# A change to a kernel

A Trainium2 kernel in raw Bass. Each change is traced through the code before it is run; then its result is given, and at the end why.

## The inputs

From the reference program:

~~~python
D_MODEL = 1024
BATCH = 1
SEQ = 512
DEPTH = 1
MEM_LEN = 256
ATT_W = D_MODEL // 2
ATT_HD = 64
ATT_HEADS = ATT_W // ATT_HD
DILATED = ((128, 1), (512, 4), (2048, 16))
BLK = 128
ML_W = D_MODEL // 2
ML_HEADS = 4
ML_HD = ML_W // ML_HEADS
CHUNK = 128
CONV_K = 4
MIX_W = ATT_W + ML_W
SPLITS = [ATT_W, 2 * ATT_W, 3 * ATT_W, 3 * ATT_W + 2 * ML_W, 3 * ATT_W + 3 * ML_W, 3 * ATT_W + 4 * ML_W]
W_IN = 3 * ATT_W + 4 * ML_W + 2 * ML_HEADS
XA_HEADS = 4
XA_HD = D_MODEL // XA_HEADS
D_FF = ((8 * D_MODEL // 3 + 255) // 256) * 256
REL_BUCKETS = 32
REL_MAX_DIST = 2048
ALPHA = (2 * DEPTH) ** 0.25
BETA = (8 * DEPTH) ** -0.25
LN_EPS = 1e-5
NEG = -1e30
kernel_name = 'hymba_dilated_mlstm_macaron_deepnorm'
_drawn_inputs = setup_inputs
def setup_inputs(seed: int = 0) -> dict:
    key = jax.random.key(seed)
    ks = jax.random.split(key, 20)
    f32 = jnp.float32
    nrm = lambda k, shape, scale: jax.random.normal(k, shape, f32) * scale
    return {
        'x': nrm(ks[0], (BATCH, SEQ, D_MODEL), 1.0),
        'mem': nrm(ks[1], (BATCH, MEM_LEN, D_MODEL), 1.0),
        'rel_bias': nrm(ks[2], (REL_BUCKETS, ATT_HEADS), 0.1),
        'ln_g': 1.0 + nrm(ks[3], (DEPTH, 4, D_MODEL), 0.02),
        'ln_b': nrm(ks[4], (DEPTH, 4, D_MODEL), 0.02),
        'ffn_w_gate': nrm(ks[5], (DEPTH, 2, D_MODEL, D_FF), D_MODEL ** -0.5),
        'ffn_w_up': nrm(ks[6], (DEPTH, 2, D_MODEL, D_FF), D_MODEL ** -0.5),
        'ffn_w_down': nrm(ks[7], (DEPTH, 2, D_FF, D_MODEL), BETA * D_FF ** -0.5),
        'w_in': nrm(ks[8], (DEPTH, D_MODEL, W_IN), D_MODEL ** -0.5),
        'conv_w': nrm(ks[9], (DEPTH, CONV_K, 2 * ML_W), CONV_K ** -0.5),
        'conv_b': nrm(ks[10], (DEPTH, 2 * ML_W), 0.02),
        'ig_bias': nrm(ks[11], (DEPTH, ML_HEADS), 0.1),
        'fg_bias': jnp.linspace(3.0, 6.0, ML_HEADS, dtype=f32)[None] + nrm(ks[12], (DEPTH, ML_HEADS), 0.1),
        'ml_norm_g': 1.0 + nrm(ks[13], (DEPTH, ML_W), 0.02),
        'w_out': nrm(ks[14], (DEPTH, MIX_W, D_MODEL), BETA * MIX_W ** -0.5),
        'xq_w': nrm(ks[15], (DEPTH, D_MODEL, D_MODEL), D_MODEL ** -0.5),
        'xkv_w': nrm(ks[16], (DEPTH, D_MODEL, 2 * D_MODEL), D_MODEL ** -0.5),
        'xo_w': nrm(ks[17], (DEPTH, D_MODEL, D_MODEL), BETA * D_MODEL ** -0.5),
    }
def setup_inputs(seed=0):
    import zlib
    import numpy as np
    out = dict(_drawn_inputs(seed))
    spreads = {}
    factors = {'rel_bias': 8.0, 'conv_b': 8.0, 'ig_bias': 8.0, 'ml_norm_g': 8.0}
    for name, (base, spread) in spreads.items():
        noise = np.random.default_rng([zlib.crc32(name.encode()), seed]).standard_normal(out[name].shape)
        drawn = base * np.exp(spread * noise) if base else spread * noise
        out[name] = __import__('jax').numpy.asarray(drawn.astype(out[name].dtype))
    for name, factor in factors.items():
        out[name] = (out[name] * factor).astype(out[name].dtype)
    return out
~~~

## The kernel

This version passes the check below. Parts that the changes do not touch are left out, as marked.

~~~python
import math
from contextlib import ExitStack
import concourse.bass as bass
from concourse import mybir
F32 = mybir.dt.float32
F32R = mybir.dt.float32r
ALU = mybir.AluOpType
ACT = mybir.ActivationFunctionType
AXX = mybir.AxisListType.X
P = 128
LN_EPS = 1e-5
MAX_F32 = 3.4e38
ALPHA = 2 ** 0.25
RAW = 3
# ... lines 15 to 20 stand in the diff
def lin(const, per, i):
    return const if i is None else const + i * per
class Steps:
    def __init__(self, eng, sem):
        self.eng, self.sem, self.base, self.k = eng, sem, 0, 0
    def inc(self, ins):
        self.k += 1
        ins.then_inc(self.sem, 1)
    def link(self, ins):
        self.inc(ins)
        self.eng.wait_ge(self.sem, self.base + self.k)
    def enter(self, i, per):
        self.outer = self.base + self.k
        self.base, self.k = self.outer + i * per, 0
    def leave(self, rounds, per):
        assert self.k == per, (self.k, per)
        self.base, self.k = self.outer + rounds * per, 0
def macaron_layer(nc, x, mem_cols, ln_g, ln_b, units, gate_cols, ig_bias, fg_bias, ml_g,
                  bias_by_key, lnm, conv_cols, g_rows, out):
    S, D = x.shape[1], x.shape[2]
    KT = D // P
    NB = S // P
    MB = mem_cols.shape[2] // P
    FT = FFN_TILES
    AH = bias_by_key.shape[0]
    AW = D // 2
# ... lines 47 to 49 left out
    MW = D // 2
    XH = 4
    XSCALE = (D // XH) ** -0.5
# ... lines 53 to 56 left out
    assert (S, D, MB, MW // MH, KT, HD, CK) == (512, 1024, 2, P, 8, 64, 4)
    assert FT % 3 == 1 and (FT - TAIL) % SPL == 0 and SPL == 2 * RAW
# ... lines 59 to 67 left out
    U_WO = U_XK + KT
    U_XV = U_WO + KT
    U_XQ = U_XV + KT
    U_XO = U_XQ + KT
# ... lines 72 to 78 left out
    DOWN = [(U_F1 + 2 * FT, FT, 0), (U_WO, KT, FT), (U_XO, KT, FT + KT), (U_F2 + 2 * FT, FT, FT + 2 * KT)]
# ... lines 80 to 90 left out
    with ctx:
        KB = 1024
# ... lines 93 to 98 left out
        def sb(name, shape, dt=F32):
            n = 4
            for s in shape[1:]:
                n *= s
            t = at(name, shape, cursor[0], dt)
            cursor[0] += -(-n // 32) * 32
            assert cursor[0] <= start + size, "SBUF is full"
            return t
        xn = sb("xn", [P, NB, D])
        whi = [sb(f"whi{s}", [P, D], F32R) for s in range(SPL)]
        wlo = [sb(f"wlo{s}", [P, D], F32R) for s in range(SPL)]
        raw = [sb(f"raw{s}", [P, D]) for s in range(RAW)]
        ident = sb("ident", [P, P])
        mlg = sb("mlg", [P, MW])
        gbias = sb("gbias", [MH, 2])
        lnm_sb = sb("lnm_sb", [P, S])
        ccol = sb("ccol", [P, CK * KT + KT])
        nmax = sb("nmax", [P, NA])
        rsum = sb("rsum", [P, NA])
        rinv = sb("rinv", [P, NA])
        acol = sb("acol", [P, NB, MH])
        emin = sb("emin", [P, NB, MH])
        den = sb("den", [P, NB])
        hst = sb("hst", [P, NB, 6])
        hmv = sb("hmv", [P, MH, NB, 2])
        hrs = sb("hrs", [P, MH, NB])
# ... lines 125 to 130 stand in the diff
        gb_at = cursor[0]
        gb = at("gb", [P, 2, D], gb_at)
        craw = [at(f"craw{s}", [P, S + CK - 1], gb_at + s * 2080) for s in range(2)]
        cy = [at(f"cy{s}", [P, S], gb_at + 4160 + s * 2048) for s in range(2)]
        cursor[0] += 4160 + 4096
        hs_at = cursor[0]
        ar_at = hs_at + 24 * KB
        hhi = [at(f"hhi{s}", [P, S], hs_at + s * 4 * KB, F32R) for s in range(SPL)]
# ... lines 139 to 185 left out
        vmh = at("vmh", [P, MB, D], ar + 72 * KB, F32R)
        vml = at("vml", [P, MB, D], hs_at + 16 * KB, F32R)
        qxh = [at(f"qxh{s}", [P, S], ar + (80 + 2 * s) * KB, F32R) for s in range(4)]
        qxl = [at(f"qxl{s}", [P, S], ar + (40 + 2 * s) * KB, F32R) for s in range(4)]
        squares = [at(f"squares{n}", [P, D], ar + (64 if n < 2 else 32) * KB) for n in range(4)]
        centered = [at(f"centered{n}", [P, D], ar + (68 if n < 2 else 36) * KB) for n in range(4)]
        cursor[0] += 185 * KB // 2
        assert cursor[0] <= start + size, (cursor[0], start + size)
        ps = [ctx.enter_context(nc.psum_tensor(f"ps{b}", [P, 512], F32)) for b in range(8)]
        def sem(name):
            return ctx.enter_context(nc.semaphore(name))
# ... lines 197 to 203 left out
        gb_in = sem("gb_in")
# ... lines 205 to 207 left out
        pool_step = sem("pool_step")
        hi_done = sem("hi_done")
        lo_done = sem("lo_done")
        unit_used = sem("unit_used")
# ... lines 212 to 214 left out
        wg_done = sem("wg_done")
        eg_ready = sem("eg_ready")
        h_done = sem("h_done")
        grp_done = sem("grp_done")
        acc_done = sem("acc_done")
        mean_done = sem("mean_done")
# ... lines 221 to 226 stand in the diff
        first_lo_done = sem("first_lo_done")
        pj_ev = sem("pj_ev")
        head_hi_done = sem("head_hi_done")
        head_lo_done = sem("head_lo_done")
        kl_zeroed = sem("kl_zeroed")
        grow_ready = sem("grow_ready")
# ... lines 233 to 286 left out
        v_step = sem("v_step")
# ... lines 288 to 297 left out
        def _(sp):
# ... lines 299 to 303 left out
            sp.dma_start(raw[0][:, 0:S], units[0][:, 0:S]).then_inc(first_x_in, 16)
            sp.dma_start(raw[0][:, S:], units[0][:, S:]).then_inc(raw_in[0], 16)
            for c in range(1, SPL):
                load(c)
            with sp.Fori(1, U_END // SPL) as i:
                for c in range(SPL):
# ... lines 310 to 316 stand in the diff
        @block.gpsimd
        def _(pool):
            nc.gpsimd.memset(ident[:, :], 0.0).then_inc(pool_step, 1)
            pool.wait_ge(pool_step, 1)
            nc.gpsimd.affine_select(out=ident[:, :], in_=ident[:, :], compare_op=ALU.not_equal, fill=1.0,
                                    base=0, pattern=[[-1, P]], channel_multiplier=1).then_inc(pool_ok, 1)
# ... lines 323 to 330 left out
            def load_gb(n):
                pool.dma_start(gb[:, 0, :], ln_g[0, n].partition_broadcast(P)).then_inc(gb_in, 16)
                pool.dma_start(gb[:, 1, :], ln_b[0, n].partition_broadcast(P)).then_inc(gb_in, 16)
            load_gb(0)
            for b in range(NB):
                pool.dma_start(xn[:, b, :], x[0, b * P:(b + 1) * P, :]).then_inc(x_in[b], 16)
            pool.wait_ge(small_in, 16 * SMALL)
            pool.wait_ge(unit_used, U_VA)
            pool.wait_ge(pool_ok, 2)
            for s in range(2):
                for e in range(2):
                    other = slice(HD - e * HD, P - e * HD)
# ... lines 343 to 348 left out
            def bias_masked(h):
                pool.wait_ge(wb_in[h % 2], 16 * (h // 2 + 1))
                nc.gpsimd.tensor_tensor(wb[h % 2][:, :], wb[h % 2][:, :], lnm_sb[:, :], ALU.add).then_inc(wb_ready, 1)
# ... lines 352 to 367 left out
            nc.gpsimd.affine_select(out=gdiag[:, :, :], in_=gsp[:, :, :].rearrange("p h (b c) -> p (h b) c", b=NB),
                                    compare_op=ALU.is_ge, fill=1e30, base=0, pattern=[[0, MH * NB], [1, P]],
                                    channel_multiplier=-1).then_inc(gdiag_done, 1)
            pool.wait_ge(pv_done, 2 * AH)
            pool.dma_start(memn[:, :, :], mem_cols).then_inc(mem_in, 16)
            pool.wait_ge(conv_out, 2 * MH)
            load_gb(1)
            pool.wait_ge(xl_ready, NX)
# ... lines 376 to 381 stand in the diff
            def need(u, i=None):
                pe.wait_ge(lo_done, lin(u + 1, SPL, i))
            def three(dst, lh, ll, rh, rl, start, stop):
                mm(dst, lh, rh, start=start, stop=False)
                mm(dst, lh, rl, start=False, stop=False)
                return mm(dst, ll, rh, start=False, stop=stop)
            def cols_part(u, dst, xh, xl, k0, k1, rows=slice(None), used=True):
                s = u % SPL
                for k in range(k0, k1):
                    last = three(dst, whi[s][:, k * P:(k + 1) * P], wlo[s][:, k * P:(k + 1) * P],
                                 xh[:, k, rows], xl[:, k, rows], k == 0, k == KT - 1)
                if k1 == KT and used:
                    last.then_inc(unit_used, 1)
            def transpose_rows(n, b):
                pe.wait_ge(ln_done, NB * (n - 1) + b + 1)
                for k in range(KT):
                    last = nc.tensor.transpose(ps[2 * b + k // 4][:, (k % 4) * P:(k % 4 + 1) * P],
                                               xn[:, b, k * P:(k + 1) * P], ident[:, :])
                last.then_inc(xtr_done, 1)
            def ffn_up(n):
                u0, xh, xl = U_FFN[n], xth[3 * n], xtl[3 * n]
                def tile(f, i=None):
                    bank = 2 * (f % 3)
# ... lines 405 to 407 left out
                    cols_part(u0 + 2 * f, ps[bank][:, :], xh, xl, 0, KT)
                    need(u0 + 2 * f + 1, i)
                    cols_part(u0 + 2 * f + 1, ps[bank + 1][:, :], xh, xl, 0, KT)
                if n == 0:
                    cols = [slice(u * P, (u + 1) * P) for u in range(4)]
# ... lines 413 to 423 left out
                    last.then_inc(unit_used, 1)
                    for k in range(1, KT):
                        need(k)
                        for u in range(4):
                            cols = slice(u * P, (u + 1) * P)
                            last = three(ps[u][:, :], whi[k % SPL][:, cols], wlo[k % SPL][:, cols],
                                         xh[:, k, :], xl[:, k, :], False, k == KT - 1)
                        last.then_inc(unit_used, 1)
                else:
                    pe.wait_ge(xlo_done, NB * 2 + 2)
                    for u in range(3):
                        need(u0 + u)
                        cols_part(u0 + u, ps[u][:, 0:256], xh, xl, 0, KT, slice(0, 256), False)
# ... lines 437 to 440 left out
                    for u in range(3):
                        cols_part(u0 + u, ps[u][:, 256:512], xh, xl, 0, KT, slice(256, 512))
                    need(u0 + 3)
                    cols_part(u0 + 3, ps[3][:, :], xh, xl, 0, KT)
                tile(2)
                with pe.Fori(1, FT // 3) as i:
# ... lines 447 to 458 stand in the diff
            def need_both(n, k, i=None):
                need(DOWN[n][0] + k, i)
                pe.wait_ge(hlo_done, lin(DOWN[n][2] + k + 1, SPL, i))
            def open_block(n, b, k0=0, k1=TAIL, used=False):
                for k in range(k0, k1):
                    if b == 3:
                        need_both(n, k)
                    last = product(n, k, b, k == 0, False)
                    if used:
                        last.then_inc(unit_used, 1)
            def down(n, order, first):
                nk = DOWN[n][1]
                def k_tile(k, i=None):
                    need_both(n, k, i)
                    opening = k == 0 and i is None
                    for b in order:
                        if opening:
                            first(b)
                        last = product(n, k, b, opening, False)
                    last.then_inc(unit_used, 1)
                if nk > KT:
                    for k in range(SPL):
                        k_tile(k)
                    with pe.Fori(1, (nk - TAIL) // SPL) as i:
                        for k in range(SPL):
                            k_tile(k, i)
                else:
                    for b in order:
                        first(b)
                        open_block(n, b, used=b == order[-1])
# ... lines 489 to 494 stand in the diff
                            last = product(n, k, b, False, k == nk - 1, (half,))
                            if end:
                                last.then_inc(unit_used, 1)
                        if not end:
                            last.then_inc(acc_done, 1)
                    if n < 3 and b in (1, 2):
                        transpose_rows(n + 1, b - 1)
            def rows_block(u0, b, dst, xh, xl):
                for t in range(4):
                    if b == 0:
                        need(u0 + t)
                    s = (u0 + t) % SPL
                    for kk in range(2):
                        k = 2 * t + kk
                        last = three(dst, xh[:, k, b * P:(b + 1) * P], xl[:, k, b * P:(b + 1) * P],
                                     whi[s][:, kk * 512:(kk + 1) * 512], wlo[s][:, kk * 512:(kk + 1) * 512],
                                     k == 0, k == KT - 1)
                    if b == NB - 1:
                        last.then_inc(unit_used, 1)
# ... lines 514 to 580 left out
            def values(h, part):
                i0 = 2 * part
                pe.wait_ge(p_lo_done, NB * h + i0 + 2)
                if part == 0 and h == 1:
                    pe.wait_ge(acol_done, 1)
                    pe.wait_ge(emin_done, 1)
                if part == 0 and h >= 2:
                    pe.wait_ge(att_out, h - 1)
                for j in range(i0 + 2):
                    i = max(i0, j)
                    dst = ps[4 + h % 2][:, i * P:(i0 + 2) * P]
                    for high, p in ((True, (pah, pbh)[part]), (False, (pal, pbl)[part])):
                        if part == 0:
# ... lines 594 to 654 left out
            def mem_key(t):
# ... lines 656 to 660 left out
                for half in range(2):
                    if t == 0:
                        pe.wait_ge(mlo_done, half + 1)
# ... lines 664 to 708 left out
            for k in range(KT):
# ... lines 710 to 713 left out
                for b in range(MB):
                    for half in range(2):
                        c = slice(half * 512, half * 512 + 512)
                        last = three(ps[2 * b + half][:, :], mth[:, k, b * P:(b + 1) * P],
                                     mtl[:, k, b * P:(b + 1) * P], whi[u % SPL][:, c], wlo[u % SPL][:, c],
                                     k == 0, k == KT - 1)
                last.then_inc(unit_used, 1)
# ... lines 721 to 729 left out
            for n in range(NX + 4):
# ... lines 731 to 741 left out
                elif n == NX - NB:
                    need_both(2, 0)
                    pe.wait_ge(xq_lo_done, KT - 1)
                    product(2, 0, 3, True, False, (0,))
                    need_both(2, 1)
                    product(2, 1, 3, False, False, (0,))
                if n < NX:
# ... lines 749 to 757 left out
                    for c in range(2):
                        s, rows = (2 * h + c) % 4, slice(i * P, (i + 1) * P)
                        last = three(ps[n % 2][:, 0:MB * P], qxh[s][:, rows], qxl[s][:, rows],
                                     kmh[:, 2 * h + c, :], kml[:, 2 * h + c, :], c == 0, c == 1)
                    last.then_inc(xl_ready, 1)
                if n >= 6 and (n - 6) % NB < 2:
# ... lines 764 to 768 left out
                    for b in range(MB):
                        cols = slice((2 * h + c) * P, (2 * h + c + 1) * P)
                        last = three(ps[4 + c][:, :], vmh[:, b, cols], vml[:, b, cols],
# ... lines 772 to 776 left out
                elif n < NX:
                    k = n - NX + NB
                    product(2, k, 3, k == 0, False, (1,))
                    if 0 < k < NB - 1:
                        need_both(2, k + 1)
                        product(2, k + 1, 3, False, False, (0,))
# ... lines 783 to 791 left out
        def _(act):
            step = Steps(act, a_step)
            def fn(*a, **k):
                return nc.scalar.activation(*a, **k)
            def split(c, i=None):
# ... lines 797 to 799 left out
                if i is not None or c >= SPL:
                    act.wait_ge(unit_used, lin(c - SPL + 1, SPL, i))
                fn(whi[c % SPL][:, :], raw[c % RAW][:, :], ACT.Copy).then_inc(hi_done, 1)
            def split_act(n, k, src, i=None):
                u0, nk, h0 = DOWN[n]
                if i is not None or k >= SPL:
                    act.wait_ge(unit_used, lin(u0 + k - SPL + 1, SPL, i))
                fn(hhi[(h0 + k) % SPL][:, :], src, ACT.Copy).then_inc(hhi_done, 1)
            def x_hi(n, b):
                act.wait_ge(xtr_done, NB * (n - 1) + b + 1)
                for h in range(2):
                    fn(xth[n][:, 4 * h:4 * h + 4, b * P:(b + 1) * P],
                       ps[2 * b + h][:, :].rearrange("p (k c) -> p k c", k=4), ACT.Copy).then_inc(xhi_done, 1)
            def inv_std(n, b):
                act.wait_ge(mean_done, NB * n + b + 1)
                step.link(fn(squares[n][:, :], xn[:, b, :], ACT.Square, bias=nmean[:, b:b + 1],
# ... lines 816 to 821 stand in the diff
                return hb[n][:, bass.ds(k * S + i * (SPL * S), S)]
            def split_h(n, k, i=None):
                act.wait_ge(h_done, lin(FT * n + k + 1, SPL, i))
                split_act(3 * n, k, h_tile(n, k, i), i)
            def split_mt(n, k):
                if n == 1 and k < PAIRS:
# ... lines 828 to 831 left out
            def ffn_up(n):
                u0 = U_FFN[n]
                act.preload_act_table_set("exp_and_others")
                def tile(f, i=None):
                    split(u0 + 2 * f + AHEAD, i)
                    act.wait_ge(unit_used, lin(u0 + 2 * f + 1, SPL, i) if n or f >= 2 or i is not None else KT)
                    if i is not None or n or f >= 3:
                        act.wait_ge(h_done, lin(FT * n + f - 2, 3, i))
                    fn(eg[n][f % 3][:, :], ps[2 * (f % 3)][:, :], ACT.Tanh, scale=0.5).then_inc(eg_ready, 1)
# ... lines 841 to 843 left out
                if n == 0:
                    act.wait_ge(small_in, 16 * SMALL)
                    act.wait_ge(pool_ok, 2)
                    fn(wg[:, :, 0:GW], wg_raw[:, :, :], ACT.Copy).then_inc(wg_hi_done, 1)
# ... lines 848 to 853 left out
            def ffn_down(n):
                u0 = DOWN[3 * n][0]
                act.preload_act_table_set("natural_log_exp_and_others")
                with act.Fori(0, (FT - TAIL) // SPL) as i:
# ... lines 858 to 862 left out
            def mt_down(n):
                split(DOWN[n][0] + AHEAD)
                split(DOWN[n][0] + 1 + AHEAD)
                for k in range(4, KT):
                    split_mt(n, k)
                    if k < 6:
                        split(DOWN[n][0] + k - 2 + AHEAD)
                tail(n)
            def tail(n):
                ut = DOWN[n][0] + DOWN[n][1] - TAIL
                split(ut + AHEAD)
                inv_std(n, 0)
                split(ut + AHEAD + 1)
                inv_std(n, 1)
                if n < 3:
                    x_hi(n + 1, 0)
                inv_std(n, 2)
                if n < 3:
# ... lines 881 to 888 stand in the diff
                    act.wait_ge(first_x_in, 16)
                else:
                    act.wait_ge(raw_in[k % RAW], 16 * (k // RAW + 1))
                fn(xth[0][:, k, :], raw[k % RAW][:, 0:S], ACT.Copy).then_inc(xhi_done, 1)
                if k == 0:
                    act.wait_ge(raw_in[0], 16)
                if k >= SPL:
                    act.wait_ge(unit_used, k - SPL + 1)
                end = 256 if k == 0 else 512
                fn(whi[k % SPL][:, 0:end], raw[k % RAW][:, S:S + end], ACT.Copy).then_inc(hi_done, 1)
# ... lines 899 to 902 left out
            def evacuate(g, dst, ready, value, func=ACT.Copy, scale=1.0, bank=None):
                act.wait_ge(ready, value)
                src = ps[6 + g % 2 if bank is None else bank][:, :]
                if len(dst.shape) == 3:
                    src = src.rearrange("p (h c) -> p h c", h=dst.shape[1])
                fn(dst, src, func, scale=scale).then_inc(pj_ev, 1)
            def va_block(b):
                ready = (grp_done, b + 1) if b < 3 else (unit_used, U_VA + 4)
                evacuate(b, vs[b][:, :, 0:HD], *ready, bank=2 * b)
# ... lines 912 to 921 left out
            fn(r_f[:, :], ps[1][32:GW, :], ACT.Copy).then_inc(f_ready, 1)
            fn(r_e[:, :], ps[1][96:64 + GW, :], ACT.Copy).then_inc(f_ready, 1)
            fn(r_a[:, :], ps[1][64:64 + MH, :], ACT.Copy).then_inc(f_ready, 1)
            def half(e):
                return slice(e * HD, e * HD + HD)
            def q_hi(p):
                act.wait_ge(unit_used, U_QK + 2 * p + 1)
                for e in range(2):
                    fn(qs[p % 2][e][half(e), :], ps[6 + G_QK % 2][half(e), :], ACT.Copy, scale=HD ** -0.5)\
                        .then_inc(head_hi_done, 1)
            def k_hi(p, e):
                act.wait_ge(unit_used, U_QK + 2 * p + 2)
                for d in (e, 1 - e):
                    fn(kh[p % 2][e][half(d), :], ps[7 - G_QK % 2][half(e), :], ACT.Copy).then_inc(head_hi_done, 1)
            def conv_tile(t):
                if t >= 2:
                    act.wait_ge(conv_out, t - 1)
                evacuate(G_CONV[t], craw[t % 2][:, CK - 1:], unit_used, U_CONV[t] + 1)
            def conv_tanh(t):
                act.wait_ge(conv_y, t + 1)
                fn(craw[t % 2][:, CK - 1:], cy[t % 2][:, :], ACT.Tanh, scale=0.5).then_inc(conv_tanh_done, 1)
# ... lines 943 to 945 left out
            step.link(fn(r_e[:, :], r_e[:, :], ACT.Exp, scale=-1.0))
            fn(r_e[:, :], r_e[:, :], ACT.Ln, bias=1.0).then_inc(flog_done, 1)
# ... lines 948 to 950 left out
            def exp_min():
                act.wait_ge(gcol_ready, 1)
                act.wait_ge(acol_done, 1)
                fn(emin[:, :, :], ps[5][:, 16:32].rearrange("p (b c) -> p b c", b=NB), ACT.Exp)\
                    .then_inc(emin_done, 1)
            def probs(n):
                w = (n % NB + 1) * P
                act.wait_ge(lg_done, n + 1)
                fn(lg[n % 3][:, 0:w], lg[n % 3][:, 0:w], ACT.Exp, bias=nmax[:, n:n + 1], scale=-1.0,
                   accum_out=rsum[:, n:n + 1]).then_inc(p_done, 1)
            def p_hi(n):
# ... lines 962 to 965 left out
                fn(prob_blocks(pah, pbh, i), transposed(n), ACT.Copy).then_inc(p_hi_done, 1)
            def part_copy(h):
                t, e = divmod(h, 2)
                act.wait_ge(pv_done, 2 * h + 2)
                fn(mt[1][half(e), t * S:(t + 1) * S], ps[4 + h % 2][half(1 - e), :], ACT.Copy).then_inc(part_done, 1)
            def mt_copy(h):
                act.wait_ge(ot_done, h + 1)
                t = PAIRS + h
                fn(mt[1][:, t * S:(t + 1) * S], ps[3][:, :], ACT.Copy).then_inc(mt_ev, 1)
# ... lines 975 to 994 left out
            def vm_block(b):
                ready = (grp_done, 3 + b + 1) if b < 3 else (unit_used, U_VM + 4)
                evacuate(G_VM + b, vx[:, b, :, 0:P], *ready)
            def om_block(b):
                ready = (grp_done, 6 + b + 1) if b < 3 else (unit_used, U_OM + 4)
                evacuate(G_OM + b, om[:, b, :], *ready, func=ACT.Tanh, scale=0.5)
# ... lines 1001 to 1012 left out
            def weights(h, j):
# ... lines 1014 to 1020 left out
                last = fn(ew[j % 2][:, 0:P], gdiag[:, s, :], ACT.Exp, scale=-1.0, bias=acol[:, j, h:h + 1])
                if j < NB - 1:
                    last = fn(ew[j % 2][:, P:S - j * P], gsp[:, h, (j + 1) * P:S], ACT.Exp, scale=-1.0,
                              bias=acol[:, j, h:h + 1])
                last.then_inc(e_done, 1)
            def head_std(h0, h1):
                act.wait_ge(hvar_done, h1)
                step.link(fn(hrs[:, h0:h1, :], hmv[:, h0:h1, :, 1], ACT.Ln, bias=eps_col[:, 0:1]))
                fn(hrs[:, h0:h1, :], hrs[:, h0:h1, :], ACT.Exp, scale=-0.5).then_inc(hr_done, 1)
            def mem_hi(b):
                act.wait_ge(mem_in, 16)
                fn(mth[:, 4 * b:4 * b + 4, :], memn[:, 4 * b:4 * b + 4, :], ACT.Copy).then_inc(mhi_done, 1)
            def key_tile(t):
                act.wait_ge(unit_used, U_XK + t + 1)
                fn(km[:, t, :], ps[6 + t % 2][:, 0:MB * P], ACT.Copy).then_inc(xk_ev, 1)
# ... lines 1036 to 1101 left out
            def key_hi(half):
                act.wait_ge(xk_ev, KT)
                act.wait_ge(ln_done, NB * 2)
                rows = slice(4 * half, 4 * half + 4)
                fn(kmh[:, rows, :], km[:, rows, :], ACT.Copy).then_inc(xk_hi_done, 1)
# ... lines 1107 to 1112 left out
            act.wait_ge(unit_used, U_XV + KT)
            for b in range(MB):
                for h in range(2):
                    fn(vmh[:, b, h * 512:(h + 1) * 512], ps[2 * b + h][:, :], ACT.Copy).then_inc(xv_ev, 1)
            def query(t):
                act.wait_ge(unit_used, U_XQ + t + 1)
                fn(qxh[t % 4][:, :], ps[6 + t % 2][:, :], ACT.Copy, scale=XSCALE).then_inc(xq_ev, 1)
# ... lines 1120 to 1123 left out
            for n in range(NX + 5):
                if n % 2 == 0 and 2 <= n <= 12:
                    query(1 + n // 2)
                if 2 <= n < NX + 2:
# ... lines 1128 to 1131 left out
                    fn(xph[h % 2][:, :, i * P:(i + 1) * P],
                       ps[2 + n % 2][:, 0:MB * P].rearrange("p (b c) -> p b c", b=MB), ACT.Copy).then_inc(xt_ev, 1)
                if n < NX:
# ... lines 1135 to 1137 left out
                    fn(xp[n % 3][:, :], ps[n % 2][:, 0:MB * P], ACT.Exp, bias=nmax[:, n:n + 1],
                       accum_out=rsum[:, n:n + 1]).then_inc(xe_done, 1)
                if n % 2 == 1 and n < 12:
                    split(U_XQ + 2 + n // 2 + AHEAD)
                if n >= 7 and (n - 7) % NB < 2:
# ... lines 1143 to 1145 left out
                    fn(mt[2][:, t * S:(t + 1) * S], ps[4 + c][:, :], ACT.Copy).then_inc(mt_ev, 1)
# ... lines 1147 to 1153 left out
        def _(dve):
            v = nc.vector
            step = Steps(dve, v_step)
            def split(c, i=None):
# ... lines 1158 to 1160 left out
                v.tensor_tensor(wlo[c % SPL][:, :], raw[c % RAW][:, :], whi[c % SPL][:, :].bitcast(F32),
                                ALU.subtract).then_inc(lo_done, 1)
            def split_act(n, k, src, i=None):
                u0, nk, h0 = DOWN[n]
                s = (h0 + k) % SPL
                dve.wait_ge(hhi_done, lin(h0 + k + 1, SPL, i))
                v.tensor_tensor(hlo[s][:, :], src, hhi[s][:, :].bitcast(F32), ALU.subtract).then_inc(hlo_done, 1)
            def x_lo(n, b):
                for h in range(2):
                    dve.wait_ge(xhi_done, KT + 2 * (NB * (n - 1) + b) + h + 1)
                    blk = (slice(None), slice(4 * h, 4 * h + 4), slice(b * P, (b + 1) * P))
                    last = v.tensor_tensor(xtl[n][blk], ps[2 * b + h][:, :].rearrange("p (k c) -> p k c", k=4),
                                           xth[n][blk].bitcast(F32), ALU.subtract)
                last.then_inc(xlo_done, 1)
            def norm(n, b):
                for h in range(2):
                    if b < NB - 1 or h == 0:
                        dve.wait_ge(acc_done, (2 * NB - 1) * n + 2 * b + h + 1)
                    else:
                        dve.wait_ge(unit_used, DOWN[n][0] + DOWN[n][1])
                    if n == 0 and h == 0:
                        dve.wait_ge(x_in[b], 16)
                    half = xn[:, b, h * 512:(h + 1) * 512]
                    step.inc(v.scalar_tensor_tensor(out=half, in0=half, scalar=ALPHA, in1=ps[2 * b + h][:, :],
                                                    op0=ALU.mult, op1=ALU.add, accum_out=xsum[:, b, h:h + 1]))
                dve.wait_ge(v_step, step.base + step.k)
                v.tensor_scalar(nmean[:, b:b + 1], xsum[:, b, 0:1], xsum[:, b, 1:2], -1.0 / D, ALU.add, ALU.mult)\
                    .then_inc(mean_done, 1)
                dve.wait_ge(gb_in, 32 * (n + 1))
                dve.wait_ge(mean_done, NB * n + b + 1)
                step.link(v.scalar_tensor_tensor(out=centered[n][:, :], in0=xn[:, b, :], scalar=nmean[:, b:b + 1],
                                                 in1=gb[:, 0, :], op0=ALU.add, op1=ALU.mult))
                dve.wait_ge(rstd_done, NB * n + b + 1)
                if n < 3:
                    v.scalar_tensor_tensor(out=xn[:, b, :], in0=centered[n][:, :], scalar=rstd[:, b:b + 1],
                                           in1=gb[:, 1, :], op0=ALU.mult, op1=ALU.add).then_inc(ln_done, 1)
                else:
                    for h in range(2):
# ... lines 1199 to 1204 stand in the diff
            def split_mt(n, k):
                split_act(n, k, mt[n][:, k * S:(k + 1) * S])
            def ffn_up(n):
                u0 = U_FFN[n]
                def tile(f, i=None):
                    split(u0 + 2 * f + AHEAD, i)
                    split(u0 + 2 * f + AHEAD + 1, i)
                    e, bank = eg[n][f % 3], 2 * (f % 3)
                    dve.wait_ge(eg_ready, lin(FT * n + f + 1, 3, i))
                    step.link(v.scalar_tensor_tensor(out=e[:, :], in0=e[:, :], scalar=1.0, in1=ps[bank][:, :],
                                                     op0=ALU.add, op1=ALU.mult))
                    dve.wait_ge(unit_used, lin(u0 + 2 * f + 2, SPL, i) if n or f or i is not None else KT)
                    dst = hb[n][:, f * S:(f + 1) * S] if i is None else hb[n][:, bass.ds(f * S + i * (3 * S), S)]
                    v.scalar_tensor_tensor(out=dst, in0=e[:, :], scalar=0.25, in1=ps[bank + 1][:, :],
                                           op0=ALU.mult, op1=ALU.mult).then_inc(h_done, 1)
                for f in range(3):
                    tile(f)
                if n == 0:
                    dve.wait_ge(wg_hi_done, 1)
                    v.tensor_tensor(wg[:, :, 64:], wg_raw[:, :, :], wg[:, :, 0:GW].bitcast(F32), ALU.subtract)\
                        .then_inc(wg_done, 1)
                with dve.Fori(1, FT // 3) as i:
                    step.enter(i - 1, 3)
                    for f in range(3):
                        tile(f, i)
                step.leave(FT // 3 - 1, 3)
# ... lines 1231 to 1233 left out
            def ffn_down(n):
                u0 = DOWN[3 * n][0]
                with dve.Fori(0, (FT - TAIL) // SPL) as i:
# ... lines 1237 to 1241 left out
            def mt_down(n):
                split(DOWN[n][0] + AHEAD)
                split(DOWN[n][0] + 1 + AHEAD)
                for k in range(4, KT):
                    split_mt(n, k)
                    if k < 6:
                        split(DOWN[n][0] + k - 2 + AHEAD)
                tail(n)
            def tail(n):
                ut = DOWN[n][0] + DOWN[n][1] - TAIL
                split(ut + AHEAD)
                norm(n, 0)
                split(ut + AHEAD + 1)
                norm(n, 1)
                if n < 3:
                    x_lo(n + 1, 0)
                norm(n, 2)
                if n < 3:
# ... lines 1260 to 1267 stand in the diff
            v.tensor_copy(whi[0][:, 256:512], raw[0][:, S + 256:]).then_inc(first_hi_done, 1)
            for k in range(KT):
                dve.wait_ge(xhi_done, k + 1)
                last = v.tensor_tensor(xtl[0][:, k, :], raw[k % RAW][:, 0:S], xth[0][:, k, :].bitcast(F32), ALU.subtract)
                if k == 0:
# ... lines 1273 to 1276 left out
                v.tensor_tensor(wlo[k % SPL][:, 0:512], raw[k % RAW][:, S:], whi[k % SPL][:, 0:512].bitcast(F32),
                                ALU.subtract).then_inc(lo_done, 1)
            ffn_up(0)
            ffn_down(0)
            def v_lo(b):
                dve.wait_ge(pj_ev, b + 1)
                src = ps[2 * b][:, :].rearrange("p (h c) -> p h c", h=AH)
                v.tensor_tensor(vs[b][:, :, HD:], src, vs[b][:, :, 0:HD].bitcast(F32), ALU.subtract)\
# ... lines 1285 to 1294 left out
            def half(e):
                return slice(e * HD, e * HD + HD)
            def q_lo(p):
                for e in range(2):
                    dve.wait_ge(head_hi_done, 6 * p + 1 + e)
                    v.scalar_tensor_tensor(out=qs[p % 2][e][half(1 - e), :], in0=ps[6 + G_QK % 2][half(e), :],
                                           scalar=HD ** -0.5, in1=qs[p % 2][e][half(e), :].bitcast(F32),
                                           op0=ALU.mult, op1=ALU.subtract).then_inc(head_lo_done, 1)
            def k_lo(p, e):
                dve.wait_ge(head_hi_done, 6 * p + 4 + 2 * e)
                v.tensor_tensor(kl[p % 2][e][half(e), :], ps[7 - G_QK % 2][half(e), :],
                                kh[p % 2][e][half(e), :].bitcast(F32), ALU.subtract).then_inc(head_lo_done, 1)
            for s in range(2):
                step.link(v.memset(craw[s][:, 0:CK - 1], 0.0))
            step.link(v.memset(r_one[:, :], 1.0))
            split(U_QK + 4)
            dve.wait_ge(f_ready, 2)
            step.link(v.scalar_tensor_tensor(out=r_f[:, :], in0=r_f[:, :], scalar=gbias[:, 1:2], in1=r_e[:, :],
                                             op0=ALU.add, op1=ALU.add))
            v.scalar_tensor_tensor(out=r_e[:, :], in0=r_f[:, :], scalar=-1.0, in1=r_f[:, :],
                                   op0=ALU.mult, op1=ALU.max).then_inc(fabs_done, 1)
            dve.wait_ge(f_ready, 3)
            v.scalar_tensor_tensor(out=r_ig[:, :], in0=ps[1][0:MH, :], scalar=gbias[:, 0:1], in1=r_a[:, :],
                                   op0=ALU.add, op1=ALU.add).then_inc(ig_done, 1)
            q_lo(0)
            dve.wait_ge(flog_done, 1)
            step.link(v.scalar_tensor_tensor(out=r_f[:, :], in0=r_f[:, :], scalar=0.0, in1=r_e[:, :],
                                             op0=ALU.min, op1=ALU.subtract))
            step.link(v.tensor_tensor_scan(r_sum[:, :], r_one[:, :], r_f[:, :], 0.0, ALU.mult, ALU.add))
            dve.wait_ge(ig_done, 1)
            step.link(v.tensor_tensor(r_a[:, :], r_ig[:, :], r_sum[:, :], ALU.subtract))
            step.link(v.tensor_tensor_scan(grow[:, :], r_a[:, :], r_a[:, :], 0.0, ALU.max, ALU.max))
            v.scalar_tensor_tensor(out=r_f[:, :], in0=r_sum[:, :], scalar=-1.0, in1=grow[:, :],
                                   op0=ALU.mult, op1=ALU.subtract).then_inc(rows_done, 1)
            k_lo(0, 0)
            k_lo(0, 1)
            def logits(n):
# ... lines 1332 to 1338 left out
                v.tensor_tensor_reduce(out=lg[n % 3][:, 0:w], in0=ps[n % 2][:, 0:w], in1=wb[h % 2][:, S - w:S],
                                       scale=-1.0, scalar=MAX_F32, op0=ALU.add, op1=ALU.min,
                                       accum_out=nmax[:, n:n + 1]).then_inc(lg_done, 1)
            def scale_p(n):
                w = (n % NB + 1) * P
                dve.wait_ge(p_done, n + 1)
                step.link(v.reciprocal(rinv[:, n:n + 1], rsum[:, n:n + 1]))
                v.tensor_scalar(lg[n % 3][:, 0:w], lg[n % 3][:, 0:w], rinv[:, n:n + 1], None, ALU.mult)\
                    .then_inc(p_scaled, 1)
            def p_lo(n):
                dve.wait_ge(p_hi_done, n + 1)
                v.tensor_tensor(prob_blocks(pal, pbl, n % NB), transposed(n),
                                prob_blocks(pah, pbh, n % NB).bitcast(F32), ALU.subtract).then_inc(p_lo_done, 1)
            def add_part(h):
                t, e = divmod(h, 2)
                dve.wait_ge(part_done, h + 1)
                o = mt[1][half(e), t * S:(t + 1) * S]
                v.tensor_tensor(o, ps[4 + h % 2][half(e), :], o, ALU.add).then_inc(att_out, 1)
            def conv(t):
# ... lines 1358 to 1360 left out
                step.link(v.tensor_scalar(y[:, :], r[:, 0:S], ccol[:, c:c + 1],
                                          ccol[:, CK * KT + c:CK * KT + c + 1], ALU.mult, ALU.add))
                for j in range(1, CK):
                    last = v.scalar_tensor_tensor(out=y[:, :], in0=r[:, j:j + S], scalar=ccol[:, KT * j + c:KT * j + c + 1],
                                                  in1=y[:, :], op0=ALU.mult, op1=ALU.add)
                    if j < CK - 1:
                        step.link(last)
                last.then_inc(conv_y, 1)
            def silu(t):
# ... lines 1370 to 1373 left out
                v.scalar_tensor_tensor(out=qk[t % 4][:, :], in0=e, scalar=1.0, in1=y[:, :],
                                       op0=ALU.add, op1=ALU.mult).then_inc(conv_out, 1)
# ... lines 1376 to 1406 left out
            def sigmoid_om(b):
                dve.wait_ge(pj_ev, evacuated(G_OM + b))
                v.tensor_scalar(om[:, b, :], om[:, b, :], 1.0, 0.5, ALU.add, ALU.mult).then_inc(om_done, 1)
            def weigh(h, j):
# ... lines 1411 to 1418 left out
                v.scalar_tensor_tensor(out=pt[(NA + s) % PTS][:, 0:w], in0=ps[j % 2][:, 0:w], scalar=float(P) ** -0.5 / 4,
                                       in1=ew[j % 2][:, 0:w], op0=ALU.mult, op1=ALU.mult).then_inc(st_done, 1)
            def gated(h):
# ... lines 1422 to 1425 left out
                if h >= 2:
                    dve.wait_ge(unit_used, U_XK)
# ... lines 1428 to 1431 left out
                dve.wait_ge(v_step, step.k + step.base)
                for c in range(2):
                    step.inc(v.tensor_tensor(den[:, 2 * c:2 * c + 2], num[c], den[:, 2 * c:2 * c + 2], ALU.max))
                dve.wait_ge(v_step, step.k + step.base)
# ... lines 1436 to 1444 left out
                dve.wait_ge(v_step, step.k + step.base)
# ... lines 1446 to 1448 left out
                dve.wait_ge(v_step, step.k + step.base)
# ... lines 1450 to 1454 left out
            def head_norm(h):
                o = ob[h]
                dve.wait_ge(v_step, step.k + step.base)
# ... lines 1458 to 1461 left out
                dve.wait_ge(v_step, step.k + step.base)
                gain = mlg[:, h * P:(h + 1) * P].unsqueeze(1).to_broadcast([P, NB, P])
                v.tensor_tensor(o[:, :, :], o[:, :, :], gain, ALU.mult).then_inc(hn_done, 1)
# ... lines 1465 to 1533 left out
            def key_lo(half):
                dve.wait_ge(xk_hi_done, half + 1)
# ... lines 1536 to 1559 left out
            def xp_lo(m):
# ... lines 1561 to 1563 left out
                v.tensor_tensor(xpl[h % 2][blk], ps[2 + m % 2][:, 0:MB * P].rearrange("p (b c) -> p b c", b=MB),
                                xph[h % 2][blk].bitcast(F32), ALU.subtract).then_inc(xt_lo_done, 1)
# ... lines 1566 to 1659 left out
~~~

## The check

Each version is built for the chip and then run in the instruction-level simulator with its race detector on. The run must end, and the outputs must be finite and agree with the reference within bounds. A version can fail by a data race, a semaphore race, a deadlock, NaN or inf, wrong values, a read of memory that it has not written, or a refusal by the build. The simulator fills memory that was never written with NaN and refuses most reads of bytes that still belong to an earlier tile.

## Change 1, to the kernel above

~~~diff
--- before.py
+++ after.py
@@ -15,6 +15,7 @@
 SPL = 6
 AHEAD = 4
 TAIL = 4
+POOL_COLS = 256
 PTS = 5
 SMALL = 6
 FFN_TILES = 22
@@ -125,6 +126,7 @@
         xsum = sb("xsum", [P, NB, 2])
         nmean = sb("nmean", [P, NB])
         sqsum = sb("sqsum", [P, NB])
+        fin = sb("fin", [P, 10])
         rstd = sb("rstd", [P, NB])
         eps_col = sb("eps_col", [P, 1])
         cursor[0] += -cursor[0] % 64
@@ -221,6 +223,12 @@
         rstd_done = sem("rstd_done")
         ln_done = sem("ln_done")
         out_ready = sem("out_ready")
+        fin_mean_done = sem("fin_mean_done")
+        fin_sq_done = sem("fin_sq_done")
+        fin_row_done = sem("fin_row_done")
+        fin_var_done = sem("fin_var_done")
+        fin_nmean_done = sem("fin_nmean_done")
+        pool_cols_done = sem("pool_cols_done")
         xtr_done = sem("xtr_done")
         xhi_done = sem("xhi_done")
         xlo_done = sem("xlo_done")
@@ -310,7 +318,8 @@
                     load(c, i)
             for b in range(NB):
                 for h in range(2):
-                    c = slice(h * 512, h * 512 + 512)
+                    mid = 640 if b == NB - 1 else 512
+                    c = slice(mid, D) if h else slice(0, mid)
                     sp.wait_ge(out_ready, 2 * b + h + 1)
                     sp.dma_start(out[0, b * P:(b + 1) * P, c], xn[:, b, c]).then_inc(row_out, 16)
             sp.wait_ge(row_out, 16 * 2 * NB)
@@ -376,6 +385,15 @@
             load_gb(2)
             pool.wait_ge(ln_done, NB * 3)
             load_gb(3)
+            top, b = D - POOL_COLS, NB - 1
+            pool.wait_ge(gb_in, 32 * 4)
+            pool.wait_ge(fin_row_done, 2)
+            pool.wait_ge(fin_nmean_done, 1)
+            nc.gpsimd.tensor_scalar(centered[3][:, top:], xn[:, b, top:], nmean[:, b:b + 1], None, ALU.add)\
+                .then_inc(pool_step, 1)
+            pool.wait_ge(pool_step, 2)
+            nc.gpsimd.tensor_tensor(centered[3][:, top:], centered[3][:, top:], gb[:, 0, top:], ALU.mult)\
+                .then_inc(pool_cols_done, 1)
         @block.tensor
         def _(pe):
             mm = nc.tensor.matmul
@@ -447,12 +465,12 @@
                     for f in range(3):
                         tile(f, i)
                 tile(FT - 1)
-            def product(n, k, b, start, stop, halves=(0, 1)):
+            def product(n, k, b, start, stop, halves=(0, 1), part=slice(0, 512), into=None):
                 u0, nk, h0 = DOWN[n]
                 u, s = u0 + k, (h0 + k) % SPL
                 for half in halves:
-                    c = slice(half * 512, half * 512 + 512)
-                    last = three(ps[2 * b + half][:, :], hhi[s][:, b * P:(b + 1) * P],
+                    c = slice(half * 512 + part.start, half * 512 + part.stop)
+                    last = three((into or ps[2 * b + half])[:, part], hhi[s][:, b * P:(b + 1) * P],
                                  hlo[s][:, b * P:(b + 1) * P], whi[u % SPL][:, c], wlo[u % SPL][:, c],
                                  start, stop)
                 return last
@@ -489,6 +507,15 @@
                 for b in range(NB):
                     for half in range(2):
                         end = b == NB - 1 and half == 1
+                        if end and n == 3:
+                            for k in range(nk - TAIL, nk):
+                                last = product(n, k, b, False, k == nk - 1, (half,), slice(0, 256))
+                            last.then_inc(acc_done, 1)
+                            pe.wait_ge(mean_done, NB * n + 1)
+                            for k in range(nk - TAIL, nk):
+                                last = product(n, k, b, k == nk - TAIL, k == nk - 1, (half,), slice(256, 512), ps[0])
+                                last.then_inc(unit_used, 1)
+                            continue
                         for k in range(nk - TAIL, nk):
                             if b == 0 and half == 0:
                                 need_both(n, k)
@@ -816,6 +843,21 @@
                              accum_out=sqsum[:, b:b + 1]))
                 step.link(fn(rstd[:, b:b + 1], sqsum[:, b:b + 1], ACT.Ln, scale=1.0 / D, bias=eps_col[:, 0:1]))
                 fn(rstd[:, b:b + 1], rstd[:, b:b + 1], ACT.Exp, scale=-0.5).then_inc(rstd_done, 1)
+            def inv_std_last():
+                b = NB - 1
+                ends = (0, 512, 768, D)
+                for g in range(3):
+                    if g == 0:
+                        act.wait_ge(fin_mean_done, 1)
+                    else:
+                        act.wait_ge(fin_row_done, g)
+                    c = slice(ends[g], ends[g + 1])
+                    fn(squares[3][:, c], xn[:, b, c], ACT.Square, scale=D ** -0.5, bias=fin[:, 3:4],
+                       accum_out=fin[:, 4 + g:5 + g]).then_inc(fin_sq_done, 1)
+                act.wait_ge(fin_sq_done, 3)
+                act.wait_ge(fin_var_done, 1)
+                step.link(fn(rstd[:, b:b + 1], fin[:, 9:10], ACT.Ln, scale=-1.0, bias=fin[:, 6:7]))
+                fn(rstd[:, b:b + 1], rstd[:, b:b + 1], ACT.Exp, scale=-0.5).then_inc(rstd_done, 1)
             def h_tile(n, k, i=None):
                 if i is None:
                     return hb[n][:, k * S:(k + 1) * S]
@@ -881,8 +923,10 @@
                     x_hi(n + 1, 1)
                 split(ut + AHEAD + 2)
                 split(ut + AHEAD + 3)
-                inv_std(n, 3)
-                if n < 3:
+                if n == 3:
+                    inv_std_last()
+                else:
+                    inv_std(n, 3)
                     x_hi(n + 1, 2)
             def split_opening(k):
                 if k == 0:
@@ -1199,6 +1243,48 @@
                         c = slice(h * 512, h * 512 + 512)
                         v.scalar_tensor_tensor(out=xn[:, b, c], in0=centered[n][:, c], scalar=rstd[:, b:b + 1],
                                                in1=gb[:, 1, c], op0=ALU.mult, op1=ALU.add).then_inc(out_ready, 1)
+            def norm_last():
+                b = NB - 1
+                ends = (0, 512, 768, D)
+                top = D - POOL_COLS
+                def rows_in(g, bank, scalar=ALPHA):
+                    c = slice(ends[g], ends[g + 1])
+                    return v.scalar_tensor_tensor(out=xn[:, b, c], in0=xn[:, b, c], scalar=scalar,
+                                                  in1=bank[:, c.start % 512:(c.stop - 1) % 512 + 1],
+                                                  op0=ALU.mult, op1=ALU.add, accum_out=fin[:, g:g + 1])
+                dve.wait_ge(acc_done, (2 * NB - 1) * 3 + 2 * b + 1)
+                step.link(rows_in(0, ps[2 * b]))
+                v.tensor_scalar(fin[:, 3:4], fin[:, 0:1], -(D ** -0.5) / 512, None, ALU.mult).then_inc(fin_mean_done, 1)
+                dve.wait_ge(acc_done, (2 * NB - 1) * 3 + 2 * b + 2)
+                rows_in(1, ps[2 * b + 1]).then_inc(fin_row_done, 1)
+                step.link(rows_in(2, ps[2 * b + 1]))
+                dve.wait_ge(fin_row_done, 1)
+                step.link(v.tensor_scalar(fin[:, 7:8], fin[:, 0:1], fin[:, 1:2], -1.0 / D, ALU.add, ALU.mult))
+                dve.wait_ge(fin_mean_done, 1)
+                step.link(v.scalar_tensor_tensor(out=fin[:, 8:9], in0=fin[:, 3:4], scalar=-(D ** 0.5), in1=fin[:, 7:8],
+                                                 op0=ALU.mult, op1=ALU.add))
+                dve.wait_ge(fin_sq_done, 2)
+                step.link(v.tensor_scalar(fin[:, 4:5], fin[:, 4:5], fin[:, 5:6], LN_EPS, ALU.add, ALU.add))
+                dve.wait_ge(gb_in, 32 * 4)
+                dve.wait_ge(unit_used, DOWN[3][0] + DOWN[3][1])
+                rows_in(2, ps[0], 1.0).then_inc(fin_row_done, 1)
+                dve.wait_ge(fin_row_done, 2)
+                v.scalar_tensor_tensor(out=nmean[:, b:b + 1], in0=fin[:, 2:3], scalar=-1.0 / D, in1=fin[:, 7:8],
+                                       op0=ALU.mult, op1=ALU.add).then_inc(fin_nmean_done, 1)
+                step.link(v.scalar_tensor_tensor(out=fin[:, 8:9], in0=fin[:, 2:3], scalar=-1.0 / D, in1=fin[:, 8:9],
+                                                 op0=ALU.mult, op1=ALU.add))
+                v.scalar_tensor_tensor(out=fin[:, 9:10], in0=fin[:, 8:9], scalar=fin[:, 8:9], in1=fin[:, 4:5],
+                                       op0=ALU.mult, op1=ALU.subtract).then_inc(fin_var_done, 1)
+                dve.wait_ge(fin_nmean_done, 1)
+                step.link(v.scalar_tensor_tensor(out=centered[3][:, 0:top], in0=xn[:, b, 0:top],
+                                                 scalar=nmean[:, b:b + 1], in1=gb[:, 0, 0:top],
+                                                 op0=ALU.add, op1=ALU.mult))
+                dve.wait_ge(rstd_done, NB * 4)
+                for c in (slice(0, 640), slice(640, D)):
+                    if c.stop == D:
+                        dve.wait_ge(pool_cols_done, 1)
+                    v.scalar_tensor_tensor(out=xn[:, b, c], in0=centered[3][:, c], scalar=rstd[:, b:b + 1],
+                                           in1=gb[:, 1, c], op0=ALU.mult, op1=ALU.add).then_inc(out_ready, 1)
             def split_h(n, k, i=None):
                 src = hb[n][:, k * S:(k + 1) * S] if i is None else hb[n][:, bass.ds(k * S + i * (SPL * S), S)]
                 split_act(3 * n, k, src, i)
@@ -1260,8 +1346,10 @@
                     x_lo(n + 1, 1)
                 split(ut + AHEAD + 2)
                 split(ut + AHEAD + 3)
-                norm(n, 3)
-                if n < 3:
+                if n == 3:
+                    norm_last()
+                else:
+                    norm(n, 3)
                     x_lo(n + 1, 2)
             step.link(v.memset(eps_col[:, :], LN_EPS))
             dve.wait_ge(raw_in[0], 16)
~~~

### Trace

1. Hunks in order.
 - `POOL_COLS = 256`.
 - `fin`, [P, 10] F32 in SBUF.
 - Six new semaphores.
 - SP output split for b = 3 at 640.
 - Pool tail: two ops on `centered[3][:, 768:]`, using `pool_step` and `pool_cols_done`.
 - `product` gains `part` and `into`.
 - PE end of `down(3)`: bank 7 columns 0:256, then bank 0 columns 256:512; touches `acc_done`, `mean_done`, `unit_used`.
 - ACT `inv_std_last`; ACT tail branch.
 - DVE `norm_last`; DVE tail branch.

2. Space for `fin`. It is 40 bytes, padded to 64, and the cursor is aligned to 64 after `eps_col`. The visible tensors sum as follows: 77824 for xn, whi, wlo and raw; about 5792 for the small ones with 32 columns each in nmax, rsum and rinv; 8256 for gb; 94720 for the arena; possibly 24576 more for the hs area. That gives 211168 at most, against about 208 KiB, so 64 to 128 more bytes fit by this sum. The lines setting `start` and `size` and some allocations are left out, so the total stays partly unformed. Nothing printed exceeds the limit.

3. `product` defaults. `part=slice(0, 512)` gives c = half*512 .. half*512+512, the old range. For the new calls half = 1: `slice(0, 256)` gives weights 512:768 into `ps[7][:, 0:256]`; `slice(256, 512)` gives weights 768:1024 into `ps[0][:, 256:512]`. Widths agree at 256.

4. Does PE lose partial sums? For k < nk-4 all 512 columns of bank 7 were accumulated by the earlier calls. The four tail tiles add into columns 0:256 with start False. Columns 256:512 keep the sum of 18 tiles, and the four tail tiles of those columns go to bank 0 with start at k = nk-4. `first_mm` there clears the bits of bank 0 only. DVE adds both: `rows_in(2, ps[2 * b + 1])` with ALPHA, then `rows_in(2, ps[0], 1.0)`. The sum is complete, with ALPHA applied once.

5. Is columns 256:512 of bank 7 read inside an open group? In bank 7 a stop is issued only with columns 0:256, at k = nk-1. The Trainium skill's PSUM page says hardware allows a synchronised read of a partial sum in mid-group, and that `last_mm` has no observable effect. The read follows `acc_done`, after PE's last write to bank 7, so no engine writes bank 7 during the read.

6. Counts on `acc_done`. n = 0..2 give 7 each, 21. For n = 3: six for b = 0..2, one for b = 3 half 0 (28), one new (29). DVE waits 3*7+7 = 28, then 29. They match.

7. Is bank 0 free? PE waits `mean_done` ≥ 13. Twelve come from n < 3, and the 13th from `norm(3, 0)`, whose mean op is issued after `dve.wait_ge(v_step, ...)` covering the reads of banks 0 and 1. ACT does not read bank 0 here, since `x_hi` runs only for n < 3. DVE reads bank 0 next only after `unit_used` reaches `DOWN[3][0] + DOWN[3][1]`, which the last tile's last matmul of the second loop supplies; matmuls complete in order. No collision remains.

8. Do the weight and `hhi` slots survive the second loop? Each k increments `unit_used` only in that loop, once, as before; `need_both` was met at b = 0, half 0. `continue` sits in the half loop and skips only the old tail.

9. DVE dependences in `norm_last`, read by read.
 - fin[0] is linked before fin[3].
 - fin[3] is waited through `fin_mean_done` before fin[8].
 - fin[1] is waited by `fin_row_done` 1 before fin[7], which is linked.
 - fin[2] is written twice; its reader follows `fin_row_done` 2.
 - fin[4] and fin[5] come from ACT after `fin_sq_done` 2, and the sum is linked.
 - fin[8] is linked both times before fin[9].
 - `nmean` col 3 is waited before `centered`.

 Each read has its wait, and all columns are written before being read.

10. ACT. g = 0 waits `fin_mean_done`, which DVE signals after the link of `rows_in(0)`, so xn 0:512 and fin[3] are ready. g = 1 waits row 1 (512:768); g = 2 waits row 2 (768:1024). DVE meanwhile writes only 768: during g = 0 and 1. fin[4:5] is rewritten by DVE after count 2, while ACT's g = 2 writes fin[6]. The Ln follows counts 3 and `fin_var_done`, so fin[6] and fin[9] are ready. `squares[3]` was last written by `inv_std(3, 2)`, which links its Square.

11. Arithmetic. fin[3] = -m0/√D with m0 the mean of the first 512. Square sums are Σ(x-m0)²/D per part. fin[7] = -(s0+s1)/D; fin[8] = m0 + fin[7] - s2/D = m0 - mean. fin[9] = (m0-mean)² - (A+B+eps). Ln of -fin[9] + fin[6] = var + eps. Exp at -0.5 gives rstd. `nmean` = -s2/D + fin[7] = -mean. Cancellation is small, because m0 is near the mean.

12. Pool. Both operands lie in SBUF, so no PSUM rule is touched. xn 768: is final at `fin_row_done` 2; `nmean` follows `fin_nmean_done`; gb follows `gb_in` 128. Could it overwrite `centered[3]` still read by `norm(3, 2)`? Those DVE reads precede the signalling DVE ops in a strict FIFO engine, with v_step waits on later ops between. Between its two ops stands `pool.wait_ge(pool_step, 2)`; one printed increment came earlier (the memset), so this one makes 2. Other Pool lines are left out, and whether they use `pool_step` cannot be read.

13. Last outputs. DVE writes xn 0:640 from centered 0:640 after `rstd_done` 16 (12 + 3 + 1), so ACT has finished reading xn. Columns 640: wait `pool_cols_done`, which covers Pool's read of xn 768: too. Pool writes 768: and DVE writes 0:768, disjoint. SP's b = 3 slices are 0:640 and 640:1024, matching counts 7 and 8 on `out_ready`.

14. Deadlock? PE needs only `norm(3, 0)`'s mean. ACT g = 0, 1 need DVE rows 0, 1; DVE's `fin_sq_done` 2 needs ACT g = 0, 1; ACT g = 2 needs DVE row 2, after PE; DVE's end needs ACT and Pool, and Pool needs DVE's `nmean`. No cycle forms. No removed wait is missed: `mean_done` 16 has no remaining waiter, as `inv_std(3, 3)` is gone too.

15. Semaphore races: each new semaphore is incremented by one engine, in order, so no wait can be met by differing increments.

16. Weighing: no fault was found. The riskiest new access is PE's reuse of bank 0, closed by `pe.wait_ge(mean_done, NB * n + 1)`. The residual doubt is the unseen `pool_step` uses and the space total. The forecast is a pass.

Verdict before the run: it passes the check (chance of passing: 86 in 100).

### Result

The version passed the check. It also gave the right result on a Trainium2 chip.

## Why change 1 passed

A near version failed with a data race:

~~~text
PsumBankConflict: PSUM bank conflict (core 0): DVE READ(ps7) and the earlier PE WRITE(ps7) both use PSUM bank 7, partitions 0-31, and nothing orders them: the earlier instruction is PE instruction #5403 and engine DVE is only synchronized with PE instructions through #5391.
Prior Instruction I-4691 :  PE Matmult out=[dt.float32@ps7_set+256:[[512, 128], [1, 256]]] in=[dt.float32r@whi5_55_set+768:[[1024, 128], [1, 256]], dt.float32r@hlo5_101_set+384:[[512, 128], [1, 128]]] start_tensor_calc=False stop_tensor_calc=True tile_size=(128, 128) tile_position=(0, 0)  update:S[unit_used]++1
[cut]
~~~

From that version to this one:

~~~diff
--- before.py
+++ after.py
@@ -466,10 +466,10 @@
                         tile(f, i)
                 tile(FT - 1)
-            def product(n, k, b, start, stop, halves=(0, 1), part=slice(0, 512)):
+            def product(n, k, b, start, stop, halves=(0, 1), part=slice(0, 512), into=None):
                 u0, nk, h0 = DOWN[n]
                 u, s = u0 + k, (h0 + k) % SPL
                 for half in halves:
                     c = slice(half * 512 + part.start, half * 512 + part.stop)
-                    last = three(ps[2 * b + half][:, part], hhi[s][:, b * P:(b + 1) * P],
+                    last = three((into or ps[2 * b + half])[:, part], hhi[s][:, b * P:(b + 1) * P],
                                  hlo[s][:, b * P:(b + 1) * P], whi[u % SPL][:, c], wlo[u % SPL][:, c],
                                  start, stop)
@@ -510,11 +510,15 @@
                         if end and n == 3:
                             for k in range(nk - TAIL, nk):
-                                last = product(n, k, b, False, False, (half,), slice(0, 256))
+                                last = product(n, k, b, False, k == nk - 1, (half,), slice(0, 256))
                             last.then_inc(acc_done, 1)
-                        part = slice(256 if end and n == 3 else 0, 512)
+                            pe.wait_ge(mean_done, NB * n + 1)
+                            for k in range(nk - TAIL, nk):
+                                last = product(n, k, b, k == nk - TAIL, k == nk - 1, (half,), slice(256, 512), ps[0])
+                                last.then_inc(unit_used, 1)
+                            continue
                         for k in range(nk - TAIL, nk):
                             if b == 0 and half == 0:
                                 need_both(n, k)
-                            last = product(n, k, b, False, k == nk - 1, (half,), part)
+                            last = product(n, k, b, False, k == nk - 1, (half,))
                             if end:
                                 last.then_inc(unit_used, 1)
@@ -1244,17 +1248,15 @@
                 ends = (0, 512, 768, D)
                 top = D - POOL_COLS
-                def rows_in(g):
+                def rows_in(g, bank, scalar=ALPHA):
                     c = slice(ends[g], ends[g + 1])
-                    v.scalar_tensor_tensor(out=xn[:, b, c], in0=xn[:, b, c], scalar=ALPHA,
-                                           in1=ps[2 * b + c.start // 512][:, c.start % 512:(c.stop - 1) % 512 + 1],
-                                           op0=ALU.mult, op1=ALU.add, accum_out=fin[:, g:g + 1])\
-                        .then_inc(fin_row_done if g else v_step, 1)
+                    return v.scalar_tensor_tensor(out=xn[:, b, c], in0=xn[:, b, c], scalar=scalar,
+                                                  in1=bank[:, c.start % 512:(c.stop - 1) % 512 + 1],
+                                                  op0=ALU.mult, op1=ALU.add, accum_out=fin[:, g:g + 1])
                 dve.wait_ge(acc_done, (2 * NB - 1) * 3 + 2 * b + 1)
-                rows_in(0)
-                step.k += 1
-                dve.wait_ge(v_step, step.base + step.k)
+                step.link(rows_in(0, ps[2 * b]))
                 v.tensor_scalar(fin[:, 3:4], fin[:, 0:1], -(D ** -0.5) / 512, None, ALU.mult).then_inc(fin_mean_done, 1)
                 dve.wait_ge(acc_done, (2 * NB - 1) * 3 + 2 * b + 2)
-                rows_in(1)
+                rows_in(1, ps[2 * b + 1]).then_inc(fin_row_done, 1)
+                step.link(rows_in(2, ps[2 * b + 1]))
                 dve.wait_ge(fin_row_done, 1)
                 step.link(v.tensor_scalar(fin[:, 7:8], fin[:, 0:1], fin[:, 1:2], -1.0 / D, ALU.add, ALU.mult))
@@ -1266,5 +1268,5 @@
                 dve.wait_ge(gb_in, 32 * 4)
                 dve.wait_ge(unit_used, DOWN[3][0] + DOWN[3][1])
-                rows_in(2)
+                rows_in(2, ps[0], 1.0).then_inc(fin_row_done, 1)
                 dve.wait_ge(fin_row_done, 2)
                 v.scalar_tensor_tensor(out=nmean[:, b:b + 1], in0=fin[:, 2:3], scalar=-1.0 / D, in1=fin[:, 7:8],
~~~

The riskiest place is bank 7 at the end. After `acc_done` reaches 29, DVE reads `ps[7]` in `rows_in(1, ps[2 * b + 1])` and `rows_in(2, ps[2 * b + 1])`, while PE still has 12 matmuls to issue for the last 256 output columns (four tiles, three matmuls each).

The near version sent those 12 into columns 256:512 of the same bank. Its message names a DVE read of ps7 against PE #5403, a write at `ps7_set+256` with `S[unit_used]++1`, while DVE was synchronized only through #5391: exactly 12 instructions earlier, the `acc_done` point. The DVE read is likely `rows_in(1)`. Different columns do not help: the message counts bank and partitions, and the skill page on PSUM also says disjoint columns of one bank and quadrant collide.

Here the 12 go to `ps[0]` through `into`, so PE writes bank 7 no more after the `acc_done` increment. Bank 0 is free because of `pe.wait_ge(mean_done, NB * n + 1)`, 13, signalled after block 0's reads of banks 0 and 1. DVE reads `ps[0]` again only after `dve.wait_ge(unit_used, DOWN[3][0] + DOWN[3][1])`.

The sum stays whole: columns 256:512 of bank 7 hold 18 tiles, added to xn scaled by ALPHA, and bank 0 holds the last four, opened with start and added to that result with scalar 1.0.

The trace in hindsight. The forecast was right. Steps 5 and 7 decided it: PE's last bank 7 write precedes `acc_done`, and `mean_done` 13 frees bank 0.

Step 10 is false in "DVE meanwhile writes only 768: during g = 0 and 1". `fin_mean_done` is signalled before `rows_in(1, ...)`, so DVE may also write xn 512:768 while ACT runs g = 0. That is harmless, as g = 0 reads 0:512 and g = 1 waits `fin_row_done` 1.

Steps 2 and 12 left doubts resting on left-out lines: the space total and other `pool_step` uses. The passing build settles the first; the clean run, with the right result on the chip, supports the second.

To carry over. When a change lets VectorE read part of a PSUM bank early, check that every later TensorE write that nothing orders after that read goes to another bank (or quadrant), not merely to other columns, and that the bank it moves to has been fully read.
